# A change to a kernel

A Trainium2 kernel in Tile. Each change is traced through the code before it is run; then its result is given, and at the end why.

## The inputs

From the reference program:

~~~python
D_MODEL = 1024
BATCH = 1
SEQ = 256
DEPTH = 1
GRID_W = 64
CTX_LEN = 256
N_HEADS_M = 4
HEAD_DIM_M = 128
W_M = N_HEADS_M * HEAD_DIM_M
N_HEADS_H = 4
HEAD_DIM_H = 128
W_H = N_HEADS_H * HEAD_DIM_H
CONV_K = 3
CHUNK_M = 64
CHUNK_H = 32
N_EXPERTS = 32
TOP_K = 4
D_EXPERT = D_MODEL
SWIGLU_LIMIT = 7.0
SWIGLU_ALPHA = 1.702
MOE_BLOCK = 256
EPS = 1e-6
SPLIT_SIZES = (2 * W_M, W_M, W_M, W_H, W_H, W_H, 2 * W_H, D_MODEL, D_MODEL, 4 * N_HEADS_M)
SPLIT_POINTS = tuple(np.cumsum(SPLIT_SIZES)[:-1].tolist())
N_IN = int(sum(SPLIT_SIZES))
kernel_name = 'hybrid_mlstm_hgrn2_moe_dit'
_drawn_inputs = setup_inputs
def setup_inputs(seed: int = 0) -> dict:
    key = jax.random.key(seed)
    ks = jax.random.split(key, 32)
    nrm = jax.random.normal
    D, F, E, H = D_MODEL, D_EXPERT, N_EXPERTS, N_HEADS_M
    i_bias = 0.1 * nrm(ks[10], (DEPTH, 2, H))
    f_bias = 3.0 + 3.0 * jax.random.uniform(ks[11], (DEPTH, 2, H))
    b_in = jnp.concatenate([0.02 * nrm(ks[12], (DEPTH, N_IN - 4 * H)),
                            jnp.concatenate([i_bias, f_bias], axis=1).reshape(DEPTH, 4 * H)], axis=-1)
    return {
        'x': nrm(ks[0], (BATCH, SEQ, D)),
        'c': nrm(ks[1], (BATCH, D)),
        'ctx': nrm(ks[2], (BATCH, CTX_LEN, D)),
        'c_ctx': nrm(ks[3], (D,)),
        'w_ada': 0.5 * D ** -0.5 * nrm(ks[4], (DEPTH, D, 6 * D)),
        'b_ada': 0.02 * nrm(ks[5], (DEPTH, 6 * D)),
        'norm_mix_pre': 1.0 + 0.05 * nrm(ks[6], (DEPTH, D)),
        'norm_mix_post': 1.0 + 0.05 * nrm(ks[7], (DEPTH, D)),
        'norm_ffn_pre': 1.0 + 0.05 * nrm(ks[8], (DEPTH, D)),
        'norm_ffn_post': 1.0 + 0.05 * nrm(ks[9], (DEPTH, D)),
        'w_in': D ** -0.5 * nrm(ks[13], (DEPTH, D, N_IN)),
        'b_in': b_in,
        'conv_w': (CONV_K * CONV_K) ** -0.5 * nrm(ks[14], (DEPTH, CONV_K, CONV_K, 2 * W_M)),
        'lb_raw': 0.1 * nrm(ks[15], (DEPTH + 1, 2, W_H)),
        'm_norm': 1.0 + 0.05 * nrm(ks[16], (DEPTH, W_M)),
        'h_norm': 1.0 + 0.05 * nrm(ks[17], (DEPTH, W_H)),
        'w_pa': W_M ** -0.5 * nrm(ks[18], (DEPTH, W_M, D)),
        'w_pb': W_H ** -0.5 * nrm(ks[19], (DEPTH, W_H, D)),
        'w_out': D ** -0.5 * nrm(ks[20], (DEPTH, D, D)),
        'w_router': D ** -0.5 * nrm(ks[21], (DEPTH, D, E)),
        'b_router': 0.01 * nrm(ks[22], (DEPTH, E)),
        'w_gu': D ** -0.5 * nrm(ks[23], (DEPTH, E, D, 2 * F)),
        'b_gu': 0.02 * nrm(ks[24], (DEPTH, E, 2 * F)),
        'w_dn': F ** -0.5 * nrm(ks[25], (DEPTH, E, F, D)),
        'b_dn': 0.02 * nrm(ks[26], (DEPTH, E, D)),
    }
def setup_inputs(seed=0):
    import zlib
    import numpy as np
    out = dict(_drawn_inputs(seed))
    spreads = {}
    factors = {'norm_ffn_post': 3.786, 'lb_raw': 8.0, 'b_router': 4.083, 'b_gu': 8.0, 'b_dn': 8.0}
    for name, (base, spread) in spreads.items():
        noise = np.random.default_rng([zlib.crc32(name.encode()), seed]).standard_normal(out[name].shape)
        drawn = base * np.exp(spread * noise) if base else spread * noise
        out[name] = __import__('jax').numpy.asarray(drawn.astype(out[name].dtype))
    for name, factor in factors.items():
        out[name] = (out[name] * factor).astype(out[name].dtype)
    return out
~~~

## The kernel

This version passes the check below. Parts that the changes do not touch are left out, as marked.

~~~python
from contextlib import ExitStack
import concourse.bass as bass
import concourse.tile as tile
from concourse import mybir
from concourse._compat import with_exitstack
F32 = mybir.dt.float32
F32R = mybir.dt.float32r
BF = mybir.dt.bfloat16
I32 = mybir.dt.int32
U32 = mybir.dt.uint32
AF = mybir.ActivationFunctionType
OP = mybir.AluOpType
AX = mybir.AxisListType
PSUM = bass.MemoryType.PSUM
P = 128
D = 1024
KB = 8
T = 256
# ... lines 19 to 27 left out
MQ, MK, MV, MO = 0, 512, 1024, 1536
HQ, HI, HG, HF = 2048, 2560, 3072, 3584
GA, GB, MG = 4608, 5632, 6656
C_ID, C_TRI, C_IOT, C_ROW, C_CM = 0, 128, 256, 320, 352
C_LM = C_CM + 256
NCONST = C_LM + NTERM * 32
def _constants():
    import numpy as np
    c = np.zeros((P, NCONST), np.float32)
    p = np.arange(P)
    c[:, C_ID:C_ID + P] = np.eye(P)
    c[:, C_CM:C_CM + P] = np.where(p[:, None] <= p[None, :], 0.0, NEG)
    c[:, C_CM + P:C_CM + 2 * P] = np.where(p[:, None] >= p[None, :], 0.0, NEG)
    s = (p % 32)[:, None]
    t = np.arange(32)[None, :]
    term = 0
    for b in LEVELS[2:]:
        same = s // (2 * b) == t // (2 * b)
        c[:, C_LM + 32 * term:][:, :32] = same & (s % (2 * b) < b) & (t % (2 * b) >= b)
        c[:, C_LM + 32 * (term + 1):][:, :32] = same & (s % (2 * b) >= b) & (t % (2 * b) < b)
        term += 2
    c[:, C_LM + 32 * term:][:, :32] = s == t
    c[:, C_TRI:C_TRI + P] = p[:, None] < p[None, :]
    c[:, C_IOT:C_IOT + 64] = np.arange(64)[None, :]
# ... lines 52 to 63 stand in the diff
        if dbg is not None and name in dbg:
            nc.gpsimd.dma_start(dbg[name], ap)
    def pool(name, space=None, stack=ctx):
        kw = {} if space is None else {"space": space}
        return stack.enter_context(tc.tile_pool(name=name, bufs=1, reuse_waits="tile", **kw))
    def bcast_rows(vec, n):
        return bass.AP(tensor=vec.tensor, offset=vec.offset, ap=[[0, P], [1, n]])
    cp = pool("cp")
    keep = pool("keep")
    ident = cp.tile([P, P], F32, name="ident")
    tri = cp.tile([P, P], BF, name="tri")
    onb = cp.tile([P, P], BF, name="onb")
    idb = cp.tile([P, P], BF, name="idb")
    iot = cp.tile([P, CAP], F32, name="iot")
    ecol = cp.tile([P, E], F32, name="ecol")
    wr_sb = cp.tile([P, KB, E], F32, name="wr_sb")
    s2c = cp.tile([P, KB], F32, name="s2c")
    a2c = cp.tile([P, KB], F32, name="a2c")
    br_sb = cp.tile([P, E], F32, name="br_sb")
    eps = cp.tile([P, 1], F32, name="eps")
    bgu = cp.tile([P, 512], F32, name="bgu")
    yss = cp.tile([P, 16], F32, name="yss")
    nwt = [cp.tile([P, w], F32, name=f"nwt{i}") for i, w in enumerate((1,) * 12 + (16,) * 2 + (2,) * 4)]
    one1 = cp.tile([P, 1], F32, name="one1")
    nc.vector.memset(one1, 1.0)
# ... lines 89 to 95 stand in the diff
    hmh = keep.tile([P, 4 * 512], F32, name="hmh")
    h_m, h_h = (hmh[:, i * D:(i + 1) * D].rearrange("p (c f) -> p c f", c=2) for i in range(2))
    xs = hmh.rearrange("p (k t) -> p k t", k=KB)
    pst = ExitStack()
    px = pool("px", PSUM)
    psm = pst.enter_context(tc.tile_pool(name="psm", bufs=1, space=PSUM, side="right", reuse_waits="tile"))
    pmm_ = ExitStack()
    pmm = pool("pmm", PSUM, pmm_)
    front = ExitStack()
    ada_sb = ctx.enter_context(tc.tile_pool(name="fa", bufs=1, side="right", reuse_waits="tile")).tile(
        [P, 2, 512], F32, name="ada_sb")
    rpool = lambda name, stack: stack.enter_context(tc.tile_pool(name=name, bufs=1, side="right", reuse_waits="tile"))
# ... lines 108 to 114 stand in the diff
    fp = pool("fp", stack=fps)
    qT = fp.tile([P, HM, T], F32, name="qT")
    kT = fp.tile([P, HM, NTOK], F32, name="kT")
    img = [fp.tile([P, 6, 66], F32, name=f"img{i}") for i in range(2)]
    cim = fp.tile([P, 258], F32, name="cim")
    msk = fp.tile([P, NCONST - C_CM], F32, name="msk")
    cmask = msk[:, 0:256].rearrange("p (d t) -> p d t", d=2)
    lmask = msk[:, 256:].rearrange("p (n t) -> p n t", t=32)
    mgb = fp.tile([P, 2], F32, name="mgb")
    wmg = fp.tile([P, KB, 16], F32, name="wmg")
    bvi = fp.tile([P, 2, 512], F32, name="bvi")
    shc = fp.tile([P, 2, KB], F32, name="shc")
    scc = fp.tile([P, 2, KB], F32, name="scc")
    lb = fp.tile([P, 8], F32, name="lb")
    olb = fp.tile([P, 8], F32, name="olb")
# ... lines 130 to 144 stand in the diff
        t = sp.tile([P, KB, 512], F32, name="aw", tag="aw", bufs=2)
        for h in range(2):
# ... lines 147 to 158 stand in the diff
    nc.gpsimd.memset(cim, 0.0)
    def ada_load(c0, k):
        w = raw_tile()
        nc.sync.dma_start(w, w_ada[k * P:(k + 1) * P, c0:c0 + 2048])
        return w
    def ada_mm(bank, w, k):
        for j in range(4):
            nc.tensor.matmul(bank[32 * j:32 * j + 32, :], cs[:, k, :], w[:, 512 * j:512 * j + 512],
                             start=(k == 0), stop=(k == KB - 1), skip_group_check=True)
# ... lines 168 to 175 stand in the diff
        return load
    n_split = [0]
    def split_tiles():
        n_split[0] += 1
        return [(ring0, ring1)[n_split[0] % 2].tile([P, 2048], F32R, name="wp", tag=t) for t in ("wh", "wl")]
    def split(w, eng):
        hi, lo = split_tiles()
        nc.scalar.copy(hi, w)
        eng.tensor_tensor(lo, w, hi.bitcast(F32), op=OP.subtract)
        return hi, lo
    def mm3(o, ls, rs, late):
        n = len(ls)
# ... lines 188 to 216 stand in the diff
        nc.scalar.activation(lb, lb, AF.Sigmoid)
    def rstd_begin(dst, src, n):
        w = dst.shape[-1]
        a, t = (nwt.pop()[:, 0:w] for _ in range(2))
        nc.vector.tensor_scalar(a, src, -0.5 / n, -0.5 * EPS, op0=OP.mult, op1=OP.add)
        nc.scalar.activation(dst, src, AF.Ln, bias=eps, scale=1.0 / n)
        ex = nc.scalar.activation(dst, dst, AF.Exp, scale=-0.5)
        def finish():
            nc.vector.tensor_mul(t, dst, dst)
            nc.vector.tensor_mul(t, t, a)
            nc.vector.scalar_tensor_tensor(dst, t, 1.5, dst, op0=OP.add, op1=OP.mult)
            return ex
# ... lines 229 to 233 left out
    def after(instructions):
        stack = ExitStack()
# ... lines 236 to 250 left out
    def tokens_T(toks):
        for i in range(2):
            for g in range(2):
                tp = psm.tile([P, 4, P], F32, name="tp", tag="A", bufs=2)
                for k in range(4):
                    tps.append(nc.tensor.transpose(tp[:, k], toks[:, i, (4 * g + k) * P:(4 * g + k + 1) * P], ident))
                dst = xs[:, 4 * g:4 * g + 4, i * P:(i + 1) * P]
                if g == 0:
                    nc.vector.tensor_copy(dst, tp)
                else:
                    nc.scalar.copy(dst, tp)
    def modulate(r, ks=range(KB)):
        for k in ks:
            sl = slice(r * T, (r + 1) * T)
            nc.vector.tensor_scalar(xh[:, k, sl], xs[:, k], scc[:, r, k:k + 1], shc[:, r, k:k + 1], op0=OP.mult,
                                    op1=OP.add)
            nc.scalar.activation(xs[:, k], xs[:, k], AF.Identity, scale=scc[:, r, k:k + 1], bias=shc[:, r, k:k + 1])
            nc.vector.tensor_sub(xl[:, k, sl], xs[:, k], xh[:, k, sl].bitcast(F32))
    def win(c0):
# ... lines 270 to 282 stand in the diff
            for j in range(4):
                nc.tensor.matmul(bank[32 * j:32 * j + 32, :], cs[:, 2 * j + s, :], ada_w[i][:, 2 * j + s],
                                 start=(s == 0), stop=(s == 1), skip_group_check=True)
        nc.vector.tensor_copy(mrow, bank)
    def ada_b(i):
        mt = psm.tile([P, 4, P], F32, name="mt", tag="tr", bufs=1)
        for s in range(4):
            nc.tensor.transpose(mt[:, s], mrow[:, s * P:(s + 1) * P], ident)
        nc.vector.tensor_reduce(msum, mt.rearrange("p s (j r) -> p s r j", r=32)[:, :, 0:2], AX.X, OP.add)
        two = slice(2 * i, 2 * i + 2)
        col = lambda c0: cols[:, c0 + 2 * i:c0 + 2 * i + 2][:, None, :].to_broadcast([P, 2, 2])
        rs_ = lambda h: msum[:, 2 * h:2 * h + 2].rearrange("p s r -> p r s")
        nc.vector.tensor_add(shc[:, :, two], rs_(0), col(B_ADA))
        nc.vector.tensor_add(scc[:, :, two], rs_(1), col(B_ADA + 8))
        nc.vector.scalar_tensor_tensor(scc[:, :, two], scc[:, :, two], 1.0, col(N_PRE), op0=OP.add, op1=OP.mult)
        modulate(0, (2 * i, 2 * i + 1))
    def first_mm(u, i):
        for k in (2 * i, 2 * i + 1):
# ... lines 301 to 336 stand in the diff
            first_mm(u, 3)
        in_order.pop()
    bi = lambda col: cols[:, B_IN + col // P:B_IN + col // P + 1]
    work = []
    sig = []
    hexp = []
    estack = []
    def step(n=1):
        for _ in range(n):
            while work:
                try:
                    next(work[0])
# ... lines 349 to 351 left out
    def blocks_T(n, *evac, late=0):
        def run(hi, lo):
            h3, l3 = (a.rearrange("p (k f) -> p k f", k=KB) for a in (hi, lo))
            for j, ev in enumerate(evac):
                def blk(j=j, ev=ev):
                    b = mm_bank()
                    cs_ = slice(j * P, (j + 1) * P)
                    mm3(b[:, 0:n], [(h3[:, k, cs_], l3[:, k, cs_]) for k in range(KB)],
                        [(xh[:, k, 0:n], xl[:, k, 0:n]) for k in range(KB)], late)
# ... lines 361 to 363 left out
    def blocks_N(ev):
        def run(hi, lo):
            h3, l3 = (a.rearrange("p (k f) -> p k f", k=KB) for a in (hi, lo))
            for i in range(2):
                def blk(i=i):
                    b = mm_bank()
                    for c2 in range(2):
                        ts_ = slice((2 * i + c2) * P, (2 * i + c2 + 1) * P)
                        mm3(b[:, c2 * 256:(c2 + 1) * 256], [(xh[:, k, ts_], xl[:, k, ts_]) for k in range(KB)],
# ... lines 373 to 376 left out
    hg1 = ExitStack()
    hg2 = ExitStack()
    st.close()
    vps = ExitStack()
# ... lines 381 to 399 left out
    def ev_hq(j):
        def ev(b):
            sg = hq_.tile([P, T], F32, name="sg", tag="sg", bufs=2)
            with after([cex]):
                sig.append(nc.scalar.activation(sg, b[:, 0:T], AF.Sigmoid, bias=bi(HQ + j * P)))
            nc.vector.scalar_tensor_tensor(hqT[:, j], b[:, 0:T], bi(HQ + j * P), sg, op0=OP.add, op1=OP.mult)
        return ev
    def ev_hf(r):
        def ev(b):
            if r % 4 < 2:
                sig.append(nc.scalar.activation(lf[r], b, AF.Sigmoid, bias=bi(HF + r * P)))
                sig.append(nc.scalar.activation(kk[r], b, AF.Sigmoid, bias=nb[:, r:r + 1], scale=-1.0))
# ... lines 412 to 419 left out
    def log_f(r):
        nc.scalar.activation(lf[r], lf[r], AF.Ln, scale=olb[:, r:r + 1], bias=lb[:, r:r + 1])
        nc.vector.tensor_scalar(kk[r], kk[r], olb[:, r:r + 1], None, op0=OP.mult)
    def last_heads():
        sg2 = []
        with after(hexp):
            for r in (2, 6, 3, 7):
                sg2.append(nc.scalar.activation(kk[r], lf[r], AF.Sigmoid, scale=-1.0))
                sg2.append(nc.scalar.activation(lf[r], lf[r], AF.Sigmoid))
        estack.append(exp_table(sg2))
# ... lines 430 to 432 left out
    def hgrn_head(h):
        q = hqT[:, h]
        rl = (h, 4 + h)
        A = hq_.tile([P, 2, T], F32, name="A", tag="A_", bufs=1)
        nc.vector.tensor_tensor_scan(A[:, 0], scm[0], lf[rl[0]][:, 0:T], 0.0, OP.mult, OP.add)
        nc.vector.tensor_tensor_scan(A[:, 1, ::-1], scm[1][:, ::-1], lf[rl[1]][:, 0:T][:, ::-1], 0.0, OP.mult, OP.add)
# ... lines 439 to 442 left out
        nc.vector.tensor_tensor_scan(G[:, 0, 0:T - 1][:, ::-1], one, lf[rl[0]][:, T + 1:NTOK][:, ::-1], 0.0, OP.mult, OP.add)
        nc.vector.tensor_tensor_scan(G[:, 1, 1:T], one, lf[rl[1]][:, T:NTOK - 1], 0.0, OP.mult, OP.add)
        hexp.append(nc.scalar.activation(G, G, AF.Exp))
# ... lines 446 to 451 left out
        nc.gpsimd.tensor_tensor(ks, kk[rl[0]][:, 0:T], kk[rl[1]][:, 0:T], op=OP.add)
        yield
        for d in range(2):
            qh, kh = (1, 0) if d == 0 else (0, 1)
            for li, B in enumerate(LEVELS):
# ... lines 457 to 463 left out
            hexp.append(nc.scalar.activation(X[:, d], X[:, d], AF.Exp))
# ... lines 465 to 467 left out
            hexp.append(nc.scalar.activation(Y[:, d, 0:2], A[:, d].rearrange("p (c t) -> p c t", c=2), AF.Exp))
            hexp.append(nc.scalar.activation(Y[:, d, 2], A[:, d, last * P:(last + 1) * P], AF.Exp, bias=end))
            hexp.append(nc.scalar.activation(Y[:, d, 3], A[:, d, first * P:(first + 1) * P], AF.Exp, scale=-1.0, bias=end))
# ... lines 471 to 474 left out
        for d in range(2):
            qh, kh = (1, 0) if d == 0 else (0, 1)
            kc = kk[rl[d]][:, 0:T]
            for li, B in enumerate(LEVELS):
# ... lines 479 to 484 left out
        tr = psm.tile([P, 2, 2, P], F32, name="trh", tag="tr", bufs=1)
        for d in range(2):
            for ch in range(2):
                nc.tensor.transpose(tr[:, d, ch], G[:, d, ch * P:(ch + 1) * P], ident)
        kt = hq_.tile([P, 2, 2, P], F32, name="kt", tag="kt", bufs=1)
        nc.scalar.activation(kt, tr, AF.Identity)
        hs = slice(h * P, (h + 1) * P)
        yield
        so = psm.tile([P, 2, P], F32, name="so", tag="O", bufs=1)
# ... lines 494 to 513 left out
        for ch in range(2):
            db = psm.tile([P, NTERM, 32], F32, name="db", tag="A", bufs=2)
# ... lines 516 to 526 left out
            nc.vector.tensor_reduce(ds_, dm.rearrange("p n t -> p t n"), AX.X, OP.add)
# ... lines 528 to 531 left out
        for ch in range(2):
            o = psm.tile([P, P], F32, name="ho_", tag="O", bufs=1)
# ... lines 534 to 538 left out
    def ev_conv(blk, with_ctx):
        wcol = lambda t: cols2[:, CONV + 8 * t + blk:CONV + 8 * t + blk + 1]
        def ev(b):
# ... lines 542 to 546 left out
            for t in range(9):
# ... lines 548 to 550 left out
                else:
                    nc.vector.scalar_tensor_tensor(y3, src, wcol(t), y3, op0=OP.mult, op1=OP.add)
            if with_ctx:
                nc.scalar.activation(cim[:, 1:257], b[:, T:NTOK], AF.Identity, bias=bi(blk * P))
                for t in range(3):
# ... lines 556 to 558 left out
                    else:
                        nc.vector.scalar_tensor_tensor(y[:, T:NTOK], src, wcol(3 + t), y[:, T:NTOK], op0=OP.mult,
                                                       op1=OP.add)
# ... lines 562 to 564 left out
    def mlstm_pool():
        hg1.close()
        M["stack"] = ExitStack()
# ... lines 568 to 572 left out
    def gates():
        mp, gi, gf, ga_, gb_, cone, gcol = (M[n] for n in ("mp", "gi", "gf", "ga", "gb", "one", "gcol"))
        for t_ in (gi, gf, gb_):
            nc.gpsimd.memset(t_, 0.0)
# ... lines 577 to 586 left out
        mm3(b, [(wz[:, k], wzl[:, k]) for k in range(KB)], [(xh[:, k], xl[:, k]) for k in range(KB)], 0)
        swap = lambda a: a.rearrange("p (h t) -> p h t", h=2)[:, ::-1, :]
        halves = lambda a: a.rearrange("p (h t) -> p h t", h=2)
        for dst, base, col in ((gi, 0, 0), (gf, 64, 1)):
            nc.scalar.activation(halves(dst[0:4]), swap(b[base:base + 4, :]), AF.Identity)
            nc.scalar.activation(dst[32:36], b[base + 32:base + 36, :], AF.Identity)
            nc.vector.tensor_scalar(dst, dst, mgb[0:R36, col:col + 1], None, op0=OP.add)
        nc.vector.scalar_tensor_tensor(ga_, gf, -1.0, gf, op0=OP.mult, op1=OP.min)
        nc.scalar.activation(ga_, ga_, AF.Exp)
        nc.scalar.activation(ga_, ga_, AF.Ln, bias=1.0)
        yield
        nc.vector.scalar_tensor_tensor(gf, gf, 0.0, ga_, op0=OP.min, op1=OP.subtract)
        nc.vector.tensor_tensor_scan(gb_[0:4], cone[0:4], gf[0:4], 0.0, OP.mult, OP.add)
        nc.vector.tensor_tensor_scan(gb_[32:36, ::-1], cone[32:36], gf[32:36, ::-1], 0.0, OP.mult, OP.add)
# ... lines 601 to 604 left out
        nc.vector.scalar_tensor_tensor(gb_, gb_, -1.0, ga_, op0=OP.mult, op1=OP.subtract)
        nc.vector.tensor_scalar(ga_, ga_, -1.0, None, op0=OP.mult)
        yield
        tg = psm.tile([P, 8, R36], F32, name="tg", tag="tr", bufs=1)
        for i, src in enumerate((gi, gb_)):
            for ch in range(4):
                nc.tensor.transpose(tg[:, 4 * i + ch], src[:, ch * P:(ch + 1) * P], ident[0:R36, 0:R36])
        nc.scalar.activation(gcol[:, 0:4], tg[:, 0:4], AF.Identity)
        nc.scalar.activation(gcol[:, 4:8], tg[:, 4:8], AF.Exp)
    def silu_qk():
        sg = hq_.tile([P, 2, NTOK], F32, name="csg", tag="Y")
        n_ = 0
        for h in range(HM):
            for a, n, sc in ((qT[:, h], T, float(P) ** -0.5), (kT[:, h], NTOK, None)):
                g = sg[:, n_ % 2, 0:n]
                n_ += 1
                sig.append(nc.scalar.activation(g, a, AF.Sigmoid))
                if sc is None:
# ... lines 623 to 638 left out
    def mlstm_head(h):
        mp, ga_ = M["mp"], M["ga"]
        sA = psm.tile([P, 2, T], F32, name="sA", tag="A", bufs=2)
        sB = psm.tile([P, 2, T], F32, name="sB", tag="A", bufs=2)
# ... lines 643 to 646 left out
        mb = psm.tile([P, 2, T], F32, name="mb", tag="tr", bufs=1)
        for d in range(2):
            lat = slice(T, NTOK) if d == 0 else slice(0, T)
            r = 32 * d + h
            nc.tensor.matmul(mb[:, d], ident[0:R36, r:r + 1].to_broadcast([R36, P]), ga_[:, lat], start=True, stop=True)
# ... lines 652 to 654 left out
        for d in range(2):
            nc.vector.tensor_tensor(nx[:, d, 0:3:2], nm[:, d].rearrange("p (c t) -> p c t", c=2),
                                    cmask[:, d:d + 1].to_broadcast([P, 2, P]), op=OP.add)
# ... lines 658 to 660 left out
        for d in range(2):
            wt = mp.tile([P, 7, P], F32, name="wt", tag=f"wt{d}", bufs=1)
            for ch in range(2):
                exps.append(nc.scalar.activation(wt[:, 2 * ch:2 * ch + 2], nm[:, d].rearrange("p (c t) -> p c t", c=2),
                                                 AF.Exp, bias=g_col(d, 0, True, ch, h)))
            lo, hi = ((4, 6), (6, 7)) if d == 0 else ((4, 5), (5, 7))
            for ch, (a, z) in enumerate((lo, hi)):
                exps.append(nc.scalar.activation(wt[:, a:z], nx[:, d, a - 4:z - 4], AF.Exp, bias=g_col(d, 0, False, ch, h)))
# ... lines 669 to 676 left out
            W.append(wt)
        yield
        for tch in range(2):
            o = psm.tile([P, 2, P + 1], F32, name="mo_", tag="O", bufs=1)
            for d in range(2):
# ... lines 682 to 687 left out
                for n, (blk, vch) in enumerate(terms):
# ... lines 689 to 695 left out
            nc.vector.reciprocal(dn2, dn2)
            dst = h_m[:, tch, h * P:(h + 1) * P]
            nc.vector.tensor_scalar(dst, o[:, 0, 0:P], dn2[:, 0:1], None, op0=OP.mult)
            nc.vector.scalar_tensor_tensor(dst, o[:, 1, 0:P], dn2[:, 1:2], dst, op0=OP.mult, op1=OP.add)
            yield
    exps = []
    L = {}
    def late_pool():
        hg2.close()
        L["stack"] = ExitStack()
# ... lines 706 to 711 left out
        L["hj"] = ada_sb[:, 0]
    def ada_rest():
        for i in range(8):
            nc.gpsimd.dma_start(ada_sb[32 * (i % 4):32 * (i % 4) + 1, i // 4, :],
                                b_ada[2048 + 512 * i:2560 + 512 * i].rearrange("(a b) -> a b", a=1))
        for hf in range(2):
# ... lines 718 to 721 left out
            nc.vector.tensor_add(ada_sb[:, hf], ada_sb[:, hf], b)
    def router_columns():
        t = psm.tile([P, 4, P], F32, name="s2t", tag="tr", bufs=1)
        ji = lambda a: a.rearrange("p (j i) -> p j i", j=2)
        for hf, rows_, dst in ((0, slice(64, 128, 32), s2c), (1, slice(0, 64, 32), a2c)):
            for i in range(4):
                nc.tensor.transpose(t[:, i], ada_sb[:, hf, i * P:(i + 1) * P], ident)
            nc.vector.tensor_copy(ji(dst), t[:, :, rows_].rearrange("p i j -> p j i"))
        nc.vector.scalar_tensor_tensor(a2c, a2c, 1.0, cols[:, N_FFN:N_FFN + KB], op0=OP.add, op1=OP.mult)
        b = psm.tile([P, E], F32, name="sbp", tag="tr", bufs=1)
# ... lines 732 to 735 left out
    def ada_rows():
        router_columns()
        dr = tc.dram_tile([8, 512], F32, name="dr")
        for hf in range(2):
            nc.sync.dma_start(dr[4 * hf:4 * hf + 4, :], ada_sb[0:P:32, hf])
        for i, dst, vec in ((0, L["g1n"], n_mix_post[0]), (3, g2n, n_ffn_post[0])):
# ... lines 742 to 750 left out
    def unit(load, run, before=None, after_=None):
        units.append((load, run, before, after_))
# ... lines 753 to 755 left out
    mq_ = [None if cc == 0 else (win(MQ + 256 * cc), blocks_T(T, ev_conv(2 * cc, False), ev_conv(1 + 2 * cc, False))) for cc in range(2)]
    mk_ = [(win(MK + 256 * cc), blocks_T(NTOK, ev_conv(4 + 2 * cc, True), ev_conv(5 + 2 * cc, True))) for cc in range(2)]
    hf_ = [(win(HF + 128 * r), blocks_T(NTOK, ev_hf(r), ev_hf(r + 1))) for r in (0, 4, 2, 6)]
    hi_ = [(win(HI + 256 * cc), blocks_N(ev_hi(cc))) for cc in range(2)]
    mv_ = [(win(MV + 256 * cc), blocks_N(ev_v(cc))) for cc in range(2)]
    def to_hgrn():
        silu_qk()
        estack.append(exp_table(sig))
# ... lines 764 to 770 left out
    def to_mlstm():
        step(100)
        mlstm_pool()
        work.append(gates())
# ... lines 775 to 789 left out
    def head_norms():
# ... lines 791 to 801 left out
        with after(exps[-8:] + [ex]):
            sg3.append(nc.scalar.activation(gmo, gmo, AF.Sigmoid))
            for j in range(HM):
                sg = hj[:, (j % 2) * T:(j % 2) * T + T]
                sg3.append(nc.scalar.activation(sg, ghg[:, j], AF.Sigmoid))
                nc.gpsimd.tensor_tensor(ghg[:, j], ghg[:, j], sg, op=OP.mult)
            for j in range(2):
                sg3.append(nc.scalar.activation(gga[:, 4 * j:4 * j + 4], gga[:, 4 * j:4 * j + 4], AF.Sigmoid))
        for i, (src, gate, nrm) in enumerate(((h_m, gmo, MN), (h_h, ghg, HN))):
            for h in range(HM):
                tr = psm.tile([P, 2, P], F32, name="tra", tag="A", bufs=2)
                for ch in range(2):
                    sl = src[:, ch, h * P:(h + 1) * P]
                    nc.vector.tensor_scalar(sl, sl, hss[:, 8 * i + 4 * ch + h:8 * i + 4 * ch + h + 1], None, op0=OP.mult)
                    nc.tensor.transpose(tr[:, ch], sl, ident)
                nc.vector.scalar_tensor_tensor(gate[:, h], tr.rearrange("p c t -> p (c t)"),
                                               cols2[:, nrm + h:nrm + h + 1], gate[:, h], op0=OP.mult, op1=OP.mult)
                hi, lo = L["aT"][:, 0, i], L["aT"][:, 1, i]
                nc.scalar.copy(hi[:, h], gate[:, h])
                nc.vector.tensor_sub(lo[:, h], gate[:, h], hi[:, h].bitcast(F32))
    sg3 = []
    first = True
    for c0, n, cnt_ in ((HG, "hg", 2), (MO, "mo", 2), (GA, "ga", 4), (GB, "gb", 4)):
        for cc in range(cnt_):
            unit(win(c0 + 256 * cc), blocks_T(T, ev_gate(n, c0, 2 * cc), ev_gate(n, c0, 2 * cc + 1)),
                 to_late if first else head_norms if (n, cc) == ("gb", 2) else None)
            first = False
    def prep(u):
        w = u[0]()
        return split(w, nc.gpsimd if n_split[0] % 3 == 2 and n_split[0] < 25 else nc.vector)
    cur = prep(units[0])
    ctmp = xr[:, 0:3 * D].rearrange("p (c d) -> p c d", c=3)
    nc.sync.dma_start(ctmp[:, 0:2], ctxt.rearrange("(t p) d -> p t d", p=P))
    cex = normalised(ctmp[:, 0:2], 1, ctmp[:, 2])
    def small_loads():
        nc.sync.dma_start(msk, consts[:, C_CM:NCONST])
# ... lines 838 to 846 stand in the diff
        nc.vector.tensor_copy(idb, tmp[:, C_ID:C_ID + P])
        nc.vector.tensor_copy(iot, tmp[:, C_IOT:C_IOT + CAP])
        nc.vector.tensor_copy(ecol, tmp[:, C_ROW:C_ROW + E])
        nc.sync.dma_start(wr_sb, w_router.rearrange("(k p) e -> p k e", p=P))
        nc.sync.dma_start(br_sb, bcast_rows(b_router, E))
        nc.sync.dma_start(bgu, b_gu.rearrange("e (j f) -> (e j) f", f=512))
    first_ev = [ev_hq(j) for j in range(4)] + [ev_conv(0, False), ev_conv(1, False)]
    for i in (4, 5, 0, 1, 2, 3):
        first_ev[i](fb[i // 2][:, (i % 2) * T:(i % 2 + 1) * T])
    ctx_tokens()
    for i, u in enumerate(units):
# ... lines 858 to 880 left out
    moe = ExitStack()
# ... lines 882 to 892 left out
    def load_gu(e, i, fill=True):
        t = chunk().rearrange("p (k f) -> p k f", k=2)
        part = lambda j, n=1: nc.sync.dma_start(t[:, j:j + n], w_gu[e, (2 * i + j) * P:(2 * i + j + n) * P, :]
# ... lines 896 to 899 left out
    def load_dn(e, i, n=4):
        t = chunk().rearrange("p (k f) -> p k f", k=4)
        for j in range(0, 4, n):
            nc.sync.dma_start(t[:, j:j + n], w_dn[e, (4 * i + j) * P:(4 * i + j + n) * P, :]
                              .rearrange("(k p) f -> p k f", p=P))
        return t
    merges = [half(w_pa, 0, HM, 0, 512), half(w_pb, 0, HM, 0, 512), half(w_pa, 0, HM, 512, 512),
              half(w_pb, 0, HM, 512, 512)]
    mraw = [merges[0]()]
    gu_first = [load_gu(0, i) for i in range(2)]
    mraw.append(merges[1]())
    t, load_c2 = load_gu(0, 2, False)
    gu_first.append(t)
    load_c2(0)
    wout = [half(w_out, 0, KB, 256 * i, 256) for i in range(4)]
# ... lines 915 to 919 left out
    yh, yl = (xl.rearrange("p k t -> p (k t)")[:, i * 2 * D:(i + 1) * 2 * D].rearrange("p (k t) -> p k t", t=T)
              for i in range(2))
    wo = [None] * 4
    def split_out(q_, hl_, eng, w):
        nc.scalar.copy(hl_[0], w)
        eng.tensor_tensor(hl_[1], w, hl_[0].bitcast(F32), op=OP.subtract)
        wo[q_] = [a.rearrange("p (k f) -> p k f", k=KB) for a in hl_]
# ... lines 927 to 929 left out
    gu_first.append(t)
    def parts_of(blks):
        for blk in blks:
            nc.scalar.copy(yh[:, blk], gga[:, blk])
        for blk in blks:
            low_part(blk)
    for n_ in range(4):
# ... lines 937 to 941 left out
        if n_ == 0:
            for j in range(2):
                nc.scalar.activation(ggb[:, 4 * j:4 * j + 4], ggb[:, 4 * j:4 * j + 4], AF.Sigmoid)
# ... lines 945 to 947 left out
        elif n_ == 2:
# ... lines 949 to 952 left out
            for q_o, t in ((2, L["moh"].rearrange("p a k t -> p (a k t)")), (3, hmh)):
                nc.sync.dma_start(t.rearrange("p (k f) -> p k f", k=KB),
                                  w_out[:, 256 * q_o:256 * q_o + 256].rearrange("(k p) f -> p k f", p=P))
# ... lines 956 to 959 left out
        for j2, blk in enumerate(blks):
            b = mm_bank()
            for j in range(2):
                cs_ = slice((2 * j2 + j) * P, (2 * j2 + j + 1) * P)
                mm3(b[:, j * T:(j + 1) * T], [(wh_[:, k, cs_], wl_[:, k, cs_]) for k in range(HM)],
# ... lines 965 to 978 left out
    trT = ada_sb[:, 1, 0:2 * P]
    hb1 = ada_sb.rearrange("p a b -> p (a b)").bitcast(BF).rearrange("p (c d) -> p c d", c=2)
    lsum = ada_sb[:, 1, 256:320].rearrange("p (c e) -> p c e", c=2)
    toks_ = [slice(ch * P, (ch + 1) * P) for ch in range(2)]
    banks_ = {}
    def terms(ch, q_, part, ks):
        b = banks_.setdefault((ch, q_ // 2), None)
        if b is None:
# ... lines 987 to 1001 left out
    def residual(ch, hf):
        hs_, r1 = halves_[hf], yss[:, ch:ch + 1]
        nc.vector.scalar_tensor_tensor(x1[:, ch, hs_], ybuf[:, ch, hs_], r1, x1[:, ch, hs_], op0=OP.mult, op1=OP.add)
# ... lines 1005 to 1035 left out
    trT = ada_sb[:, 1, 0:2 * P]
    lsum = ada_sb[:, 1, 256:320].rearrange("p (c e) -> p c e", c=2)
# ... lines 1038 to 1050 left out
    def turned(ch, g):
        tr = psm.tile([P, 4, P], F32, name="trr", tag="A", bufs=2)
        for k in range(4):
            nc.tensor.transpose(tr[:, k], x1[:, ch, (4 * g + k) * P:(4 * g + k + 1) * P], ident)
        return tr
    def logits(ch):
        lT = psm.tile([P, P], F32, name="lT", tag="O", bufs=1)
# ... lines 1058 to 1062 left out
    def logits_back(ch, lT):
        l_sb = trT[:, ch * P:(ch + 1) * P]
        nc.scalar.copy(l_sb, lT)
        lgs[ch] = psm.tile([P, 4, E], F32, name="lgs", tag="tr", bufs=1)
        nc.tensor.transpose(lgs[ch].rearrange("p k e -> p (k e)"), l_sb, ident)
    def select(ch):
        nc.vector.tensor_reduce(lsum[:, ch], lgs[ch].rearrange("p k e -> p e k"), AX.X, OP.add)
        nc.vector.scalar_tensor_tensor(lg[:, ch], lsum[:, ch], yss[:, 2 + ch:3 + ch], br_sb, op0=OP.mult, op1=OP.add)
# ... lines 1071 to 1075 left out
        with nc.allow_low_precision("sums of at most one 1"):
            nc.vector.tensor_reduce(mbf[:, ch], eq[:, ch].rearrange("p j e -> p e j"), AX.X, OP.add)
    def biases(e, n=CAP):
# ... lines 1079 to 1082 left out
        for u in range(2):
            for g in range(G):
                j, c0 = divmod(D * u + W * g, 512)
                nc.tensor.matmul(banks[u][n * g:n * g + n, :], ident[:, 4 * e + j:4 * e + j + 1].to_broadcast([P, n]),
                                 bgu[:, c0:c0 + W], start=True, stop=False, skip_group_check=True)
        return banks
    def token_slots(ch):
        nc.vector.tensor_scalar(big[:, ch], mbf[:, ch], -BIG, BIG, op0=OP.mult, op1=OP.add)
        nc.vector.tensor_add(R[:, ch], rk[:, ch], big[:, ch])
        nc.vector.tensor_scalar(oh0[:, ch], iot, R[:, ch, 0:1], None, op0=OP.is_equal)
    def part(i, ch, hf, eng=nc.scalar):
        d, h, x_, r2 = hb[i][:, ch, halves_[hf]], h2[:, ch, halves_[hf]], x1[:, ch, halves_[hf]], yss[:, 2 + ch:3 + ch]
        if i == 2:
            eng.tensor_tensor(d, h, hb1[:, ch, halves_[hf]], op=OP.subtract)
        elif i == 1:
            nc.scalar.copy(d, h)
        else:
            nc.scalar.activation(d, x_, AF.Identity, scale=r2)
    def rest(ch, hf, eng):
        h, x_, r2, h0 = h2[:, ch, halves_[hf]], x1[:, ch, halves_[hf]], yss[:, 2 + ch:3 + ch], hb0[:, ch, halves_[hf]]
        if eng is nc.vector:
            eng.scalar_tensor_tensor(h, x_, r2, h0, op0=OP.mult, op1=OP.subtract)
        else:
            eng.tensor_scalar(h, x_, r2, None, op0=OP.mult)
            eng.tensor_tensor(h, h, h0, op=OP.subtract)
# ... lines 1108 to 1112 left out
    def modulated(xg, xp):
        for k in range(KB):
            nc.scalar.activation(xg[:, k], xp[:, k], AF.Identity, scale=a2c[:, k:k + 1], bias=s2c[:, k:k + 1])
# ... lines 1116 to 1120 left out
    nc.scalar.copy(xT[0][0], t00)
    nc.scalar.copy(xT[0][1], t01)
# ... lines 1123 to 1135 left out
    nc.scalar.copy(xT[1][1], t11)
# ... lines 1137 to 1142 left out
    rk = psm.tile([P, 3, E], F32, name="rk", tag="O", bufs=1)
# ... lines 1144 to 1184 left out
    nc.vector.tensor_scalar(big[:, 0, 0:4], big[:, 0, 0:4], float(CAP), None, op0=OP.add)
    nc.vector.tensor_reduce(cmax, big[:, 0], AX.X, OP.max)
    nc.vector.tensor_scalar(tsm, top[:, :, 0], -1.0, None, op0=OP.mult)
    for ch in range(2):
        nc.scalar.activation(tw[:, ch], top[:, ch, 0:4], AF.Exp, bias=tsm[:, ch:ch + 1])
    nc.vector.tensor_reduce(tsm, tw, AX.X, OP.add)
    nc.vector.reciprocal(tsm, tsm)
# ... lines 1192 to 1194 left out
    nc.vector.tensor_reduce(wsel, eq.rearrange("p c j e -> p c e j"), AX.X, OP.add)
# ... lines 1196 to 1204 left out
    def sum_bias():
        wtp = pm.tile([P, T], F32, name="wtp", tag="sc", bufs=2)
        for ch in range(2):
            nc.tensor.transpose(wtp[:, ch * P:(ch + 1) * P], wT4[:, ch].rearrange("p j e -> p (j e)"), ident)
# ... lines 1209 to 1216 left out
    def load_gus(e):
        gu = gu_first if e == 0 else []
        while len(gu) < 4:
            gu.append(load_gu(e, len(gu)))
# ... lines 1221 to 1240 left out
    def slots(oh, n=CAP):
# ... lines 1242 to 1248 left out
    def gate_up(e, banks, gu, xg, n=CAP, between=()):
# ... lines 1250 to 1261 left out
        nc.scalar.activation(s, g, AF.Sigmoid, scale=1.702)
        nc.vector.tensor_scalar(u, banks[1], 7.0, -7.0, op0=OP.min, op1=OP.max)
        nc.vector.scalar_tensor_tensor(u, u, 1.0, g, op0=OP.add, op1=OP.mult)
        nc.vector.tensor_mul(u, u, s)
        return u
    def act_T(u, n=CAP):
# ... lines 1268 to 1270 left out
        for j in range(J):
            nc.tensor.transpose(tp[:, j].rearrange("p g c -> p (g c)"), u[:, j * P:(j + 1) * P], ident)
# ... lines 1273 to 1276 left out
    def down_mm(dn, aT_, hf, n=CAP):
# ... lines 1278 to 1285 left out
        nc.scalar.copy(ys[0], b)
        nc.vector.tensor_sub(ys[1], b, ys[0].bitcast(F32))
    def scatter(e, ohT, hf, first=False):
        for ch in range(2):
# ... lines 1290 to 1295 left out
            else:
                nc.vector.scalar_tensor_tensor(dst, s, wsel[:, ch, e:e + 1], dst, op0=OP.mult, op1=OP.add)
    def more_slots(e, gu, dn, first):
        nc.vector.tensor_scalar(R[:, :, e], R[:, :, e], -float(first), None, op0=OP.add)
# ... lines 1300 to 1304 left out
    def down_last(e, dn, aT_, ohT):
# ... lines 1306 to 1311 left out
        estack.append(exp_table([nc.scalar.copy(ys[0], b)]))
        nc.vector.tensor_sub(ys[1], b, ys[0].bitcast(F32))
        for ch in range(2):
            for hf in range(2):
# ... lines 1316 to 1320 left out
                nc.vector.scalar_tensor_tensor(dst, s, wsel[:, ch, e:e + 1], dst, op0=OP.mult, op1=OP.add)
# ... lines 1322 to 1331 left out
    for e in range(E):
# ... lines 1333 to 1335 left out
        if prev:
            pe, pdn, pu, paT, pohT = prev
            k = 1 if 1 < e <= NE else 4
            def first_half():
                if pe < NE:
                    paT.append(act_T(pu))
# ... lines 1342 to 1351 left out
        if e == NE:
            with after([spread]):
                for q_ in range(4):
                    nc.gpsimd.dma_start(bdn[32 * q_:32 * q_ + 32], b_dn[:, 256 * q_:256 * q_ + 256])
# ... lines 1356 to 1367 left out
    order = [i for n, i in enumerate(order) if n not in ((6 * E - 1) % NR, (6 * E - 2) % NR)]
# ... lines 1369 to 1375 left out
                    more_slots(e, gu, dn, CAP if i == 0 and e < NE else 32)
    e, dn, _, aT_, ohT = prev
    down_last(e, dn, aT_[0], ohT)
    for ch in range(2):
        r = yss[:, 4 + ch:5 + ch]
        nc.vector.tensor_add(r, yss[:, 2 * ch:2 * ch + 1], yss[:, 2 * ch + 1:2 * ch + 2])
        rstd_of(r, r, D)
        for hf in range(2):
            hs_ = slice(512 * hf, 512 * hf + 512)
            nc.vector.scalar_tensor_tensor(acc[:, ch, hs_], acc[:, ch, hs_], r, g2n[:, hs_], op0=OP.mult, op1=OP.mult)
            nc.vector.tensor_add(x1[:, ch, hs_], x1[:, ch, hs_], acc[:, ch, hs_])
# ... lines 1387 to 1396 stand in the diff
    import concourse.tile as _tile
    from concourse import mybir as _mybir
# ... lines 1399 to 1406 stand in the diff
        dt = _mybir.dt.from_np(_np.dtype(dtype))
        args.append(nc.dram_tensor(f"out_{i}_dram", shape, dt, kind="ExternalOutput").ap())
    with _tile.TileContext(nc) as tc:
        layer_kernel(tc, *args)
    r = _run(nc, [arrays], core_ids=[0])
    return r.results[0]["out_0_dram"]
~~~

## The check

Each version is built for the chip and then run in the instruction-level simulator with its race detector on. The run must end, and the outputs must be finite and agree with the reference within bounds. A version can fail by a data race, a semaphore race, a deadlock, NaN or inf, wrong values, a read of memory that it has not written, or a refusal by the build. The simulator fills memory that was never written with NaN and refuses most reads of bytes that still belong to an earlier tile. Tile gives a tile its slot at its first write; tiles of one tag take their slots in the order in which the code first writes them, while other ready work may be reordered; a deadlock over slots is found when the kernel is built.

## Change 1, to the kernel above

~~~diff
--- before.py
+++ after.py
@@ -52,12 +52,11 @@
     c[:, C_ROW:C_ROW + 32] = np.arange(32)[None, :]
     return c
 @with_exitstack
-def layer_kernel(ctx: ExitStack, tc, x, c, ctxt, c_ctx, w_ada, b_ada, n_mix_pre, n_mix_post, n_ffn_pre,
-                 n_ffn_post, w_in, b_in, conv_w, lb_raw, m_norm, h_norm, w_pa, w_pb, w_out, w_router,
-                 b_router, w_gu, b_gu, w_dn, b_dn, consts, out, dbg=None):
+def layer_kernel(ctx: ExitStack, tc, x, ctxt, w_ada, b_ada, n_mix_post, n_ffn_post, w_in, b_in, w_pa, w_pb, w_out,
+                 w_router, b_router, w_gu, b_gu, w_dn, b_dn, consts, vecs, out, dbg=None):
     nc = tc.nc
     x, ctxt, out = x[0], ctxt[0], out[0]
-    w_ada, b_ada, w_in, b_in, conv_w = w_ada[0], b_ada[0], w_in[0], b_in[0], conv_w[0]
+    w_ada, b_ada, w_in, b_in = w_ada[0], b_ada[0], w_in[0], b_in[0]
     w_pa, w_pb, w_out, w_router, b_router = w_pa[0], w_pb[0], w_out[0], w_router[0], b_router[0]
     w_gu, b_gu, w_dn, b_dn = w_gu[0], b_gu[0], w_dn[0], b_dn[0]
     def show(name, ap):
@@ -89,7 +88,7 @@
     nc.vector.memset(eps, EPS)
     nc.vector.memset(onb, 1.0)
     B_ADA, N_PRE, B_IN, N_FFN = 0, 48, 56, 108
-    CONV, LB, MN, HN = 0, 72, 88, 92
+    CONV, LB, MN, HN, COND = 0, 72, 88, 92, 96
     g2n = keep.tile([P, D], F32, name="g2n")
     xr = keep.tile([P, 4 * D], F32, name="xr")
     x1, h2 = (xr[:, i * 2 * D:(i + 1) * 2 * D].rearrange("p (c d) -> p c d", c=2) for i in range(2))
@@ -108,7 +107,7 @@
     fxh = rpool("fxh", ctx)
     fx, ringr, ring0, ring1, fs = (rpool(n, front) for n in ("fx", "ringr", "ring0", "ring1", "fs"))
     cols = fs.tile([P, 116], F32, name="cols")
-    cols2 = fs.tile([P, 96], F32, name="cols2")
+    cols2 = fs.tile([P, 112], F32, name="cols2")
     xl = fx.tile([P, KB, NTOK], F32R, name="xl")
     xh = fxh.tile([P, KB, NTOK], F32R, name="xh", tag="c8")
     fps = ExitStack()
@@ -130,15 +129,14 @@
     nb = fp.tile([P, 8], F32, name="nb")
     ss = fp.tile([P, 4], F32, name="ss")
     cs = fp.tile([P, KB, 32], F32, name="cs")
-    csig = fp.tile([P, 2, 16], F32, name="csig")
+    csig = fp.tile([P, 16], F32, name="csig")
     msum = fp.tile([P, 4, 2], F32, name="msum")
     def raw_tile():
         return ringr.tile([P, 2048], F32, name="w", tag="w", bufs=2)
     st = ExitStack()
     sp = pool("sp", stack=st)
-    rows = sp.tile([P, P], F32, name="rows")
-    rowc = bgu[0:16, 0:P]
-    rows2 = sp.tile([P, P], F32, name="rows2")
+    rows = sp.tile([P, 3 * P + 2], F32, name="rows")
+    rows2 = rows[:, P:2 * P]
     x_sb = x1
     mrow = bgu
     def ada_cols(i):
@@ -147,12 +145,12 @@
             nc.sync.dma_start(t[:, :, 256 * h:256 * h + 256], w_ada[:, D * h + 256 * i:D * h + 256 * i + 256]
                               .rearrange("(k p) f -> p k f", p=P))
         return t
-    nc.sync.dma_start(rowc[0:8], c[0].rearrange("(a b) -> a b", b=P))
-    nc.sync.dma_start(rowc[8:16], c_ctx.rearrange("(a b) -> a b", b=P))
-    nc.sync.dma_start(ident, consts[:, C_ID:C_ID + P])
-    nc.sync.dma_start(x_sb, x.rearrange("(t p) d -> p t d", p=P))
+    nc.sync.dma_start(rows, vecs)
+    nc.vector.tensor_copy(ident, rows[:, 2 * P:3 * P])
+    for i in range(2):
+        nc.sync.dma_start(x_sb[:, i], x[i * P:(i + 1) * P, :])
     ada_w = [ada_cols(0)]
-    for t_ in (mgb, ada_sb, cs):
+    for t_ in (ada_sb, cs):
         nc.vector.memset(t_, 0.0)
     for i in range(2):
         nc.gpsimd.memset(img[i], 0.0)
@@ -168,8 +166,8 @@
     def mm_bank():
         return pmm.tile([P, 512], F32, name="mm", tag="mm", bufs=3)
     def half(w_, k0, nk, c0, n):
-        def load():
-            w = raw_tile()
+        def load(w=None):
+            w = raw_tile() if w is None else w
             nc.sync.dma_start(w.rearrange("p (k f) -> p k f", f=n),
                               w_[k0 * P:(k0 + nk) * P, c0:c0 + n].rearrange("(k p) f -> p k f", p=P))
             return w
@@ -188,29 +186,19 @@
         for i, (a, b) in enumerate(((0, 0), (0, 1), (1, 0)) if late == 0 else ((0, 0), (1, 0), (0, 1))):
             for k in range(n):
                 nc.tensor.matmul(o, ls[k][a], rs[k][b], start=(i + k == 0), stop=(i == 2 and k == n - 1))
-    def conditions():
-        tc_ = psm.tile([P, 16], F32, name="tc_", tag="tr", bufs=1)
-        nc.tensor.transpose(tc_, rowc, ident[0:16, 0:16])
-        nc.vector.tensor_copy(csig[:, 1], tc_)
-        nc.scalar.activation(csig[:, 0], csig[:, 1], AF.Sigmoid)
-        nc.scalar.dma_start(rows[0:48], b_ada.rearrange("(a b) -> a b", b=P))
-        nc.scalar.dma_start(rows[48:56], n_mix_pre[0].rearrange("(a b) -> a b", b=P))
-        nc.scalar.dma_start(rows[56:108], b_in[0:6656].rearrange("(a b) -> a b", b=P))
-        nc.scalar.dma_start(rows[108:116], n_ffn_pre[0].rearrange("(a b) -> a b", b=P))
-        nc.scalar.dma_start(rows2[0:72], conv_w.rearrange("i j (a b) -> (i j a) b", b=P))
-        nc.scalar.dma_start(rows2[72:88], lb_raw.rearrange("l d (a b) -> (l d a) b", b=P))
-        nc.scalar.dma_start(rows2[88:92], m_norm[0].rearrange("(a b) -> a b", b=P))
-        nc.scalar.dma_start(rows2[92:96], h_norm[0].rearrange("(a b) -> a b", b=P))
-        nc.vector.tensor_mul(cs[:, :, 0:2], csig[:, 1].rearrange("p (r k) -> p k r", k=KB),
-                             csig[:, 0].rearrange("p (r k) -> p k r", k=KB))
     def columns():
-        tcol = psm.tile([P, 116], F32, name="tcol", tag="tr", bufs=1)
-        nc.tensor.transpose(tcol, rows[0:116], ident[0:116, 0:116])
-        nc.vector.tensor_copy(cols, tcol)
+        tcol = psm.tile([P, 2, 116], F32, name="tcol", tag="tr", bufs=1)
+        for i, n in ((1, 112), (0, 116)):
+            nc.tensor.transpose(tcol[:, i, 0:n], rows[0:n, i * P:(i + 1) * P], ident[0:n, 0:n])
+        nc.vector.tensor_copy(cols2, tcol[:, 1, 0:112])
+        cc_ = cols2[:, COND:COND + 16]
+        nc.scalar.activation(csig, cc_, AF.Exp, scale=-1.0)
+        nc.vector.tensor_scalar(csig, csig, 1.0, None, op0=OP.add)
+        nc.vector.reciprocal(csig, csig)
+        nc.vector.tensor_mul(cs[:, :, 0:2], cc_.rearrange("p (r k) -> p k r", k=KB), csig.rearrange("p (r k) -> p k r", k=KB))
+        nc.vector.tensor_copy(cols, tcol[:, 0, 0:116])
         nc.vector.tensor_scalar(nb, cols[:, B_IN + HF // P:B_IN + HF // P + 8], -1.0, None, op0=OP.mult)
-        tcol2 = psm.tile([P, 96], F32, name="tcol2", tag="O", bufs=1)
-        nc.tensor.transpose(tcol2, rows2[0:96], ident[0:96, 0:96])
-        nc.vector.tensor_copy(cols2, tcol2)
+        nc.vector.tensor_copy(mgb, rows[:, 3 * P:3 * P + 2])
     def bounds():
         nc.vector.tensor_sub(lb, cols2[:, LB:LB + 8], cols2[:, LB + 8:LB + 16])
         nc.scalar.activation(olb, lb, AF.Sigmoid, scale=-1.0)
@@ -270,13 +258,13 @@
         return half(w_in, 0, KB, c0, 256)
     NF = 3
     fw = []
-    def first_w(i):
-        w = win((HQ, HQ + 256, MQ)[i])()
+    def load_w(i):
         hl_ = split_tiles() if i < 2 else [sp.tile([P, 2048], F32R, name=n) for n in ("w2h", "w2l")]
-        nc.scalar.copy(hl_[0], w)
-        nc.vector.tensor_tensor(hl_[1], w, hl_[0].bitcast(F32), op=OP.subtract)
-        fw.append([a.rearrange("p (k f) -> p k f", k=KB) for a in hl_])
-    abank = {}
+        fw.append([a.rearrange("p (k f) -> p k f", k=KB) for a in [win((HQ, HQ + 256, MQ)[i])(None if i < 2 else sp.tile([P, 2048], F32, name="w2"))] + hl_])
+    def first_w(u, i):
+        w, hi, lo = (a[:, 2 * i:2 * i + 2] for a in fw[u])
+        nc.scalar.copy(hi, w)
+        nc.vector.tensor_tensor(lo, w, hi.bitcast(F32), op=OP.subtract)
     def ada_a(i):
         bank = psm.tile([P, 512], F32, name="ada", tag="O", bufs=1)
         for s in range(2):
@@ -301,36 +289,46 @@
             for j in range(2):
                 cs_ = slice(j * P, (j + 1) * P)
                 for n, (a, b) in enumerate(((0, 0), (0, 1), (1, 0))):
-                    nc.tensor.matmul(fb[u][:, j * T:(j + 1) * T], fw[u][a][:, k, cs_], (xh, xl)[b][:, k, 0:T],
+                    nc.tensor.matmul(fb[u][:, j * T:(j + 1) * T], fw[u][1 + a][:, k, cs_], (xh, xl)[b][:, k, 0:T],
                                      start=(k + j + n == 0), stop=(k == KB - 1 and n == 2), skip_group_check=True)
     fb = [mm_bank() for _ in range(NF)]
+    load_w(0)
+    ada_w.append(ada_cols(1))
+    load_w(1)
     with tc.manual_schedule():
         in_order.append(True)
-        conditions()
         columns()
         normalised(x_sb, 0, h2[:, 0])
         ada_a(0)
-        first_w(0)
         tokens_T(x_sb)
         ada_b(0)
-        ada_w.append(ada_cols(1))
+        first_w(0, 0)
         ada_a(1)
-        first_w(1)
         first_mm(0, 0)
+        first_w(0, 1)
+        first_w(1, 0)
         ada_b(1)
+        first_mm(0, 1)
+        first_w(1, 1)
+        first_mm(1, 0)
+        first_w(0, 2)
         ada_w.append(ada_cols(2))
-        first_mm(0, 1)
+        load_w(2)
         ada_a(2)
-        first_mm(1, 0)
         first_mm(1, 1)
-        first_w(2)
+        first_w(1, 2)
         ada_b(2)
+        first_w(2, 0)
+        first_mm(0, 2)
+        first_w(2, 1)
+        first_mm(1, 2)
         ada_w.append(ada_cols(3))
-        first_mm(0, 2)
-        first_mm(1, 2)
         ada_a(3)
-        for i in range(2):
-            first_mm(2, i)
+        first_mm(2, 0)
+        first_mm(2, 1)
+        first_w(2, 2)
+        for u in range(NF):
+            first_w(u, 3)
         ada_b(3)
         first_mm(2, 2)
         for u in range(NF):
@@ -838,9 +836,6 @@
         nc.sync.dma_start(bvi[:, 0], bcast_rows(b_in[MV:MV + 512], 512))
         nc.sync.dma_start(bvi[:, 1], bcast_rows(b_in[HI:HI + 512], 512))
         nc.sync.dma_start(wmg, w_in[:, MG:MG + 16].rearrange("(k p) f -> p k f", p=P))
-        for g, (col, pp) in enumerate(((0, 0), (0, 32), (1, 0), (1, 32))):
-            nc.sync.dma_start(mgb[pp:pp + 4, col:col + 1],
-                              b_in[MG + 4 * g:MG + 4 * g + 4].rearrange("(a b) -> a b", b=1))
         tmp = hq_.tile([P, 352], F32, name="tmp", tag="Y")
         nc.sync.dma_start(tmp, consts[:, 0:352])
         nc.vector.tensor_copy(tri, tmp[:, C_TRI:C_TRI + P])
@@ -1387,10 +1382,23 @@
         nc.sync.dma_start(out[ch * P:(ch + 1) * P], x1[:, ch])
     estack.pop().close()
     moe.close()
-_INS = ["x", "c", "ctx", "c_ctx", "w_ada", "b_ada", "norm_mix_pre", "norm_mix_post", "norm_ffn_pre", "norm_ffn_post",
-        "w_in", "b_in", "conv_w", "lb_raw", "m_norm", "h_norm", "w_pa", "w_pb", "w_out", "w_router", "b_router",
-        "w_gu", "b_gu", "w_dn", "b_dn"]
+_INS = ["x", "ctx", "w_ada", "b_ada", "norm_mix_post", "norm_ffn_post", "w_in", "b_in", "w_pa", "w_pb", "w_out", "w_router",
+        "b_router", "w_gu", "b_gu", "w_dn", "b_dn"]
 _OUTS = [((1, 256, 1024), "float32")]
+def _arrays(inputs):
+    import numpy as np
+    a = {n: np.ascontiguousarray(inputs[n]) for n in _INS}
+    a["consts"] = _constants()
+    rows = lambda *ns: np.concatenate([np.asarray(inputs[n]).reshape(-1)[:MG if n == "b_in" else None].reshape(-1, P) for n in ns])
+    v = np.zeros((P, 3 * P + 2), np.float32)
+    v[:116, 0:P] = rows("b_ada", "norm_mix_pre", "b_in", "norm_ffn_pre")
+    v[:112, P:2 * P] = rows("conv_w", "lb_raw", "m_norm", "h_norm", "c", "c_ctx")
+    v[:, 2 * P:3 * P] = a["consts"][:, C_ID:C_ID + P]
+    g = np.asarray(inputs["b_in"]).reshape(-1)[MG:MG + 16]
+    for i in range(4):
+        v[32 * (i % 2):32 * (i % 2) + 4, 3 * P + i // 2] = g[4 * i:4 * i + 4]
+    a["vecs"] = v
+    return a
 def kernel(**inputs):
     import numpy as _np
     import concourse.bacc as _bacc
@@ -1399,8 +1407,7 @@
     from concourse.bass_utils import run_bass_kernel_spmd as _run
     nc = _bacc.Bacc("TRN2", target_bir_lowering=False, num_devices=1)
     arrays, args = {}, []
-    for name in _INS + ["consts"]:
-        a = _constants() if name == "consts" else _np.ascontiguousarray(inputs[name])
+    for name, a in _arrays(inputs).items():
         arrays[f"in_{name}_dram"] = a
         args.append(nc.dram_tensor(f"in_{name}_dram", a.shape, _mybir.dt.from_np(a.dtype), kind="ExternalInput").ap())
     for i, (shape, dtype) in enumerate(_OUTS):
~~~

### Trace

1. Hunks in order.
- Signature: drops `c`, `c_ctx`, `n_mix_pre`, `n_ffn_pre`, `conv_w`, `lb_raw`, `m_norm`, `h_norm`; adds `vecs`.
- `COND = 96`; `cols2` grows from 96 to 112 columns.
- `csig` becomes [P,16]; `rows` becomes [P,386]; `rows2` is a view of it; `rowc` goes.
- One DMA fills `rows`; DVE copies `ident` from it; x loads as two DMAs; `mgb` leaves the memset list.
- `half` takes an optional destination.
- `conditions` goes; `columns` makes `cols2`, `cs`, `cols`, `nb`, `mgb`, with `tcol` on PSUM tag "tr".
- `load_w` and a two-block `first_w(u, i)` replace `first_w(i)`; a new sp tile `w2` appears; `abank` goes.
- `first_mm` indexes `fw[u][1 + a]`; the opening schedule is reordered.
- The four `mgb` DMAs go.
- Host side: `_arrays` packs `vecs`.

2. Host packing. Columns 0:128 hold b_ada 6144/128 = 48 rows, norm_mix_pre 8 (56), b_in[:6656] 52 (108), norm_ffn_pre 8 (116). These match `B_ADA, N_PRE, B_IN, N_FFN = 0, 48, 56, 108`. Columns 128:256 hold conv 9216/128 = 72, lb_raw 2*2*512/128 = 16 (88), m_norm 4 (92), h_norm 4 (96), c 8 (104), c_ctx 8 (112). COND = 96 is right, and v[:112] has the right height. The slice `[:MG if n == "b_in" else None]` parses as one upper bound. Argument order is `_INS`, then consts, then vecs, then out, which equals the new signature name by name.

3. `mgb`. Old pairs for g = 0..3 were (col 0, partition 0), (0, 32), (1, 0), (1, 32). The new index is partition 32*(i%2), column i//2: (0,0), (32,0), (0,1), (32,1) as (partition, column), so the same places. Does losing the memset leave bytes unwritten? `nc.vector.tensor_copy(mgb, rows[:, 3 * P:3 * P + 2])` writes all 128 partitions, and `np.zeros` supplies the rest. `mgb[0:R36, ...]` reads written bytes.

4. `ident`. It is written from `rows[:, 2 * P:3 * P]`, the packed identity, before the first transpose reads it. This is a DVE SBUF copy after a DMA, which Tile orders by its tracked dependency.

5. `columns`. `tcol` [P,2,116] fp32 is 928 bytes, within one 2 KiB bank. Trip i = 1 transposes rows[0:112, 128:256] into [128,112]; trip i = 0 rows[0:116, 0:128] into [128,116]. Does the second transpose harm the first? The Trainium skill's PSUM page says a clear touches bits and not data, and nothing accumulates here. DVE reads after both; Tile serialises two engines on one bank. The old `tcol2` on tag "O" is gone, so "O" starts with `ada`. `tcol` leaves "tr" after the `cols` copy, ahead of `mt` in `ada_b(0)`.

6. Condition values. `cc_` is [P,16], r-major (c, then c_ctx). exp(-x), plus 1, reciprocal gives sigmoid; for normal draws exp stays small. The product goes to `cs[:, :, 0:2]`, shape [P,8,2], as before. `for t_ in (ada_sb, cs)` still zeroes the other 30 columns first on the same tile, so `ada_a`'s 32-column weights are all written.

7. `load_w`. Trip 0: n_split = 1, ring1 tags wh/wl, raw slot 0. Trip 1: n_split = 2, ring0, raw slot 1. Trip 2: `w2` is passed in, with `w2h`/`w2l`; no ring slot. Entry order is [raw, hi, lo], so `1 + a` picks hi for 0 and lo for 1. All views are [P,8,256]. Can the raw ring stick? The next `raw_tile` is printed in `prep(units[0])`, after all `first_w(0, *)`; its split tiles use ring1, whose holder ends at `first_mm(0, 3)`, also earlier. No cycle.

8. Does every matmul find its blocks split? `first_w(u, i)` writes k = 2i, 2i+1, exactly what `first_mm(u, i)` reads. Order: w00, m00, w01, w10, m01, w11, m10, w02, m11, w12, w20, m02, w21, m12, m20, m21, w22, w03, w13, w23, m22, then the three m(u,3). Each m(u,i) follows its w(u,i). xh for pair i comes from `ada_b(i)`: m00 follows ada_b(0); m01, m10 and m11 follow ada_b(1); m02 and m12 follow ada_b(2); m22 and m(u,3) follow ada_b(3). All covered.

9. Accumulation. `start=(k + j + n == 0)` clears a bank's bits once in each `fb[u]`, at m(u,0), and j = 1 then overwrites on clear bits. Interleaving three u is safe, as each holds its own bank.

10. `mrow` (bgu) and "aw". `ada_a(i+1)` overwrites mrow only after `ada_b(i)` transposed it: b0 precedes a1, b1 a2, b2 a3. `ada_cols(2)` needs the slot read by `ada_a(0)`, printed well earlier; `ada_cols(3)` needs that of `ada_a(1)`, likewise earlier. The list append order stays 0,1,2,3. Nothing waits forward.

11. Space. `w2` adds 8192 bytes and `rows` 520 net. Left, before each tile is padded to 32 bytes: cp 5208, keep 28672, fp about 24896 (NTERM taken as 11, since its definition is left out), sp 32768 + 1544 + 8192 + 16384 = 58888; sum 117664. Right, likewise before padding: 4096 + 16384 + 16384 + 16384 + 32768 + 912 = 86928. Total about 204592 before padding, against about 208 KiB (the skill's SBUF page): between 7 and 8 KiB spare, from printed tiles only.

12. Removed names: no printed line still uses `conditions`, `abank`, `rowc`, or the dropped arguments. The left-out lines cannot be checked.

13. Operand legality: `hi`/`lo` slices are F32R outputs of the same ACT copy and DVE subtract as before, with `hi.bitcast(F32)` on a contiguous slice. Splitting x by `x_sb[:, i]` names the same bytes as the old pattern.

14. Weighing: no fault found. The riskiest new access is the piecewise split feeding `first_mm`, closed by `first_w` slicing `2 * i:2 * i + 2` before each matching call; the SBUF growth is the residual doubt. The forecast is a pass.

Verdict before the run: it passes the check (chance of passing: 88 in 100).

### Result

The version passed the check.

## Why change 1 passed

A near version deadlocked:

~~~text
DeadlockException: Deadlock detected!
Tile w_334 (needed by I-335, InstDMACopy from kernel.py::171) is waiting for a slot of tag 'w' (without tag= or offset=, a tile's tag is its name) of pool 'ringr' (bufs=2); all of that tag's slots are held by w_176, w_183.
If the tiles on a line above must be live at the same time, raise bufs= for their tag or give some of them another tag.
  line 1416, in kernel: with _tile.TileContext(nc) as tc:
~~~

From that version to this one:

~~~diff
--- before.py
+++ after.py
@@ -138,5 +138,4 @@
     rows = sp.tile([P, 3 * P + 2], F32, name="rows")
     rows2 = rows[:, P:2 * P]
-    nc.vector.tensor_copy(ident, rows[:, 2 * P:3 * P])
     x_sb = x1
     mrow = bgu
@@ -148,4 +147,5 @@
         return t
     nc.sync.dma_start(rows, vecs)
+    nc.vector.tensor_copy(ident, rows[:, 2 * P:3 * P])
     for i in range(2):
         nc.sync.dma_start(x_sb[:, i], x[i * P:(i + 1) * P, :])
@@ -167,6 +167,6 @@
         return pmm.tile([P, 512], F32, name="mm", tag="mm", bufs=3)
     def half(w_, k0, nk, c0, n):
-        def load():
-            w = raw_tile()
+        def load(w=None):
+            w = raw_tile() if w is None else w
             nc.sync.dma_start(w.rearrange("p (k f) -> p k f", f=n),
                               w_[k0 * P:(k0 + nk) * P, c0:c0 + n].rearrange("(k p) f -> p k f", p=P))
@@ -261,5 +261,5 @@
     def load_w(i):
         hl_ = split_tiles() if i < 2 else [sp.tile([P, 2048], F32R, name=n) for n in ("w2h", "w2l")]
-        fw.append([a.rearrange("p (k f) -> p k f", k=KB) for a in [win((HQ, HQ + 256, MQ)[i])()] + hl_])
+        fw.append([a.rearrange("p (k f) -> p k f", k=KB) for a in [win((HQ, HQ + 256, MQ)[i])(None if i < 2 else sp.tile([P, 2048], F32, name="w2"))] + hl_])
     def first_w(u, i):
         w, hi, lo = (a[:, 2 * i:2 * i + 2] for a in fw[u])
~~~

The place most easily broken is the raw-weight ring: `ringr` gives tag "w" `bufs=2`. `load_w(0)` and `load_w(1)` take both slots, and piecewise splitting keeps them busy: `first_w(0, 3)` and `first_w(1, 3)` still read them near the end. `load_w(2)` stands earlier inside `tc.manual_schedule()`. Had it called `raw_tile()`, it would need a slot freed only by later-ordered reads.

The near version did that: `half`'s `load()` always called `raw_tile()`. Its message says w_334, needed by a DMA copy, waits for tag 'w' of `ringr`, held by w_176 and w_183. These are likely the tiles of `load_w(2)`, `load_w(0)` and `load_w(1)`; the message gives no call names. Here `w = raw_tile() if w is None else w` with `sp.tile([P, 2048], F32, name="w2")` keeps the third load out of the ring. The next printed `raw_tile()` use is `prep(units[0])`, after all `first_w` calls.

The deciding rule, that a tile waits until a slot of its tag is free, comes from the message and the two-slot ring in the code. The deadlock was found at build, so nothing reached a chip.

The near version also placed the `ident` copy above the `dma_start` that fills `rows`, so it read `rows` before anything wrote it; the build stopped at the deadlock, so no run shows what that order would do.

The trace in hindsight. Step 7 decided it: `w2` takes "no ring slot", while both `ringr` slots stay with the first two loads until `first_w(0, 3)` and `first_w(1, 3)`. It tested the ring against `prep(units[0])` but did not spell out why a third ring tile would stick; step 14 ranked the piecewise split as riskier. Step 8's order and step 11's sums, taken before padding, recount correctly: 117664 + 86928 = 204592. Step 11 rests on printed tiles, with NTERM taken as 11, and step 12 left unseen lines open; the pass settles both space and names for the build. Step 4 correctly places the `ident` copy after the `rows` load.

To carry over. When a weight split is broken into pieces spread along a manual schedule, count how many raw tiles of the ring's tag stay live until their last piece, and check that any load ordered before those reads has its own slot.
